# A change to a kernel

A Trainium2 kernel in Tile. Each change is traced through the code before it is run; then its result is given, and at the end why.

## The inputs

From the reference program:

~~~python
D_MODEL = 1024
BATCH = 1
SEQ = 256
DEPTH = 4
GRID_W = 64
CTX_LEN = 256
N_MIXERS = 3
EPS = 1e-6
N_HEADS = 16
QK_NOPE = 64
QK_ROPE = 32
V_DIM = 64
Q_LORA = 256
KV_LORA = 128
ROPE_THETA = 10000.0
Q_BLOCK = 128
CONV_W = 31
SHORT_W = 3
POS_EMB = 33
FILTER_FO = 64
DECAY_FAST = 0.3
DECAY_SLOW = 1.5
DECAY_TARGET = 1e-2
D_FF = 2816
FFN_CONV_W = 3
N_A = (DEPTH + 2) // 3
N_B = (DEPTH + 1) // 3
N_C = DEPTH // 3
kernel_name = 'hybrid_mla_conformer_hyena_dit'
F32 = jnp.float32
~~~

The reference program's inputs, by name, type and shape:

~~~text
x: float32 [1, 256, 1024]
c: float32 [1, 1024]
ctx: float32 [1, 256, 1024]
c_ctx: float32 [1024]
ada_w: float32 [4, 1024, 6144]
ada_b: float32 [4, 6144]
norm_mix: float32 [4, 1024]
norm_ffn: float32 [4, 1024]
mla_w_dq: float32 [2, 1024, 256]
mla_q_norm: float32 [2, 256]
mla_w_uq: float32 [2, 256, 1536]
mla_w_dkv: float32 [2, 1024, 160]
mla_kv_norm: float32 [2, 128]
mla_w_ukv: float32 [2, 128, 2048]
mla_qk_gain: float32 [2, 2, 96]
mla_w_o: float32 [2, 1024, 1024]
cf_w_pw1: float32 [1, 1024, 2048]
cf_b_pw1: float32 [1, 2048]
cf_w_dw: float32 [1, 31, 1024]
cf_b_dw: float32 [1, 1024]
cf_ln_g: float32 [1, 1024]
cf_ln_b: float32 [1, 1024]
cf_w_pw2: float32 [1, 1024, 1024]
cf_b_pw2: float32 [1, 1024]
hy_w_in: float32 [1, 1024, 3072]
hy_b_in: float32 [1, 3072]
hy_w_short: float32 [1, 3, 3072]
hy_b_short: float32 [1, 3072]
hy_f_w1: float32 [1, 33, 64]
hy_f_b1: float32 [1, 64]
hy_f_w2: float32 [1, 64, 64]
hy_f_b2: float32 [1, 64]
hy_f_w3: float32 [1, 64, 2048]
hy_sin_freq: float32 [1, 64]
hy_skip: float32 [1, 1024]
hy_w_out: float32 [1, 1024, 1024]
hy_b_out: float32 [1, 1024]
ffn_w_up: float32 [4, 1024, 5632]
ffn_w_dw: float32 [4, 3, 2816]
ffn_b_dw: float32 [4, 2816]
ffn_w_down: float32 [4, 2816, 1024]
~~~

## The kernel

This version passes the check below. Parts that the changes do not touch are left out, as marked.

~~~python
import math
from itertools import chain
from contextlib import ExitStack
import numpy as np
import concourse.bass as bass
import concourse.tile as tile
from concourse import mybir
from concourse._compat import with_exitstack
from concourse.masks import make_identity
F32 = mybir.dt.float32
F32R = mybir.dt.float32r
I32 = mybir.dt.int32
# ... lines 13 to 15 left out
P = 128
D = 1024
KT = D // P
T = 512
L = 256
# ... lines 21 to 23 left out
N_HEADS = 16
NOPE = 64
PE = 32
HD = NOPE + PE
HG = 4
NG = N_HEADS // HG
QL = 256
KVL = 128
CW = QL + KVL + PE
CONV_W = 31
CPAD = (CONV_W - 1) // 2
CGRP = ((0, 2), (2, 4), (4, 6), (6, 8))
CBLK = ((0, 113, 0, 98, 0), (83, 128, 98, 98, 15), (181, 75, 196, 60, 15))
# ... lines 37 to 41 left out
RAW = 4
RING = 4
WB = 11
# ... lines 45 to 50 left out
def r(ap):
    return ap.bitcast(F32R)
# ... lines 53 to 71 left out
def kernel_body(ctx: ExitStack, tc: tile.TileContext, xT, cT, cB, ada0, ada2, adaT1, adaT2, adaT3, prm, mlp, w_c, w_ug, w_o,
# ... lines 73 to 75 left out
    const = ctx.enter_context(tc.tile_pool(name="const", bufs=1))
    main = ctx.enter_context(tc.tile_pool(name="main", bufs=1))
    wp = ctx.enter_context(tc.tile_pool(name="wp", bufs=3))
    gp = ctx.enter_context(tc.tile_pool(name="gp", bufs=GB))
    sp = ctx.enter_context(tc.tile_pool(name="sp", bufs=4))
# ... lines 81 to 88 left out
    def e_tile(shape=None):
        return gp.tile(shape or [P, T], F32, tag="g", name="e")
    ident = const.tile([P, P], F32, name="ident")
# ... lines 92 to 111 left out
    def load_w(src, *sizes, act=True):
        raw = wp.tile([P, 2048], F32, tag="raw", name="raw", bufs=RAW)
        nc.sync.dma_start(out=raw[:, 0:sum(sizes)], in_=src)
        res, at = [], 0
        for n in sizes:
            hi = wp.tile([P, 1024], F32, tag="w", name="whi", bufs=WB)
            lo = hi[:, T:2 * T] if n <= T else wp.tile([P, 1024], F32, tag="w", name="wlo", bufs=WB)
            part = raw[:, at:at + n]
            flip[0] += 1
            if act or flip[0] % 2:
                nc.scalar.activation(out=r(hi[:, 0:n]), in_=part, func=AF.Copy)
            else:
                nc.vector.tensor_copy(out=r(hi[:, 0:n]), in_=part)
            nc.vector.tensor_tensor(out=r(lo[:, 0:n]), in0=part, in1=hi[:, 0:n], op=ALU.subtract)
            res.append((hi[:, 0:n], lo[:, 0:n]))
            at += n
        return res
    def load_pair(src, m=KT, act=True):
        return [both(t, lambda a: a.rearrange("p (k m) -> p k m", k=m)) for t in load_w(src, m * P, m * P, act=act)]
    def mm3(ps, a, b, start, stop):
        ah, al = a
        bh, bl = b
        nc.tensor.matmul(out=ps, lhsT=r(ah), rhs=r(bh), start=start, stop=False)
        nc.tensor.matmul(out=ps, lhsT=r(ah), rhs=r(bl), start=False, stop=False)
        nc.tensor.matmul(out=ps, lhsT=r(al), rhs=r(bh), start=False, stop=stop)
    def both(t, f):
        return f(t[0]), f(t[1])
    def stt(o, a, s, b, op0, op1, **kw):
        nc.vector.scalar_tensor_tensor(out=o, in0=a, scalar=s, in1=b, op0=op0, op1=op1, **kw)
    def split(hi, lo, src):
        nc.scalar.activation(out=r(hi), in_=src, func=AF.Copy)
        nc.vector.tensor_tensor(out=r(lo), in0=src, in1=hi, op=ALU.subtract)
    def rsqrt_seed(eng, v, n, tag):
        y = sp.tile([P, n], F32, tag=tag + "y", name="rsy", bufs=2)
        eng.tensor_scalar(out=y.bitcast(I32), in0=v.bitcast(I32), scalar1=-0.5, scalar2=SEED, op0=ALU.mult, op1=ALU.add)
        return y, sp.tile([P, n], F32, tag=tag + "u", name="rsu", bufs=2)
    def rsqrt(v, n, tag):
        y, u = rsqrt_seed(nc.vector, v, n, tag)
        t = sp.tile([P, n], F32, tag=tag + "t", name="rst", bufs=2)
        stt(u, v, -SEED_B, y, ALU.mult, ALU.mult)
        nc.vector.tensor_tensor(out=u, in0=u, in1=y, op=ALU.mult)
        stt(y, u, SEED_A, y, ALU.add, ALU.mult)
        nc.vector.tensor_tensor(out=u, in0=v, in1=y, op=ALU.mult)
        nc.vector.tensor_tensor(out=u, in0=u, in1=y, op=ALU.mult)
        nc.vector.tensor_scalar(out=t, in0=u, scalar1=0.375, scalar2=-1.25, op0=ALU.mult, op1=ALU.add)
        nc.vector.tensor_tensor(out=t, in0=t, in1=u, op=ALU.mult)
        stt(y, t, 1.875, y, ALU.add, ALU.mult)
# ... lines 159 to 161 left out
    def rsqrt_few(v, n, tag):
        y = sp.tile([P, n], F32, tag=tag + "y", name="rsy", bufs=2)
        nc.gpsimd.tensor_tensor(out=y, in0=v, in1=nhalf[:, 0:n], op=ALU.pow)
        return y
    def rsqrt_side(v, n, tag):
        eng = nc.gpsimd
        y, u = rsqrt_seed(eng, v, n, tag)
        t = sp.tile([P, n], F32, tag=tag + "t", name="rst", bufs=2)
        for i in range(2):
            eng.tensor_tensor(out=u, in0=y, in1=y, op=ALU.mult)
            eng.tensor_tensor(out=u, in0=u, in1=v, op=ALU.mult)
            if i == 0:
                eng.tensor_scalar(out=t, in0=u, scalar1=-SEED_B, scalar2=SEED_A, op0=ALU.mult, op1=ALU.add)
            else:
# ... lines 176 to 180 left out
    def warm(func, after):
        t = sp.tile([P, 1], F32, tag="warm", name="warm", bufs=2)
        nc.scalar.activation(out=t, in_=after, func=func)
    mods = {}
    def mod_tile(li):
        if li not in mods:
            mods[li] = main.tile([P, 48, 2], F32, tag="mod", name="mod", bufs=2)
        return mods[li]
    def ada_group(li, g, early=False):
        mod_tile(li)
        ps = pa.tile([P, T], F32, tag="ada", name="ada")
# ... lines 192 to 195 left out
                raws = [wp.tile([P, 2048], F32, tag="raw", name="raw", bufs=RAW)]
# ... lines 197 to 210 left out
    def settle():
        if not late:
            return
        li, g, sb = late.pop()
        tr = ps_tr()
# ... lines 216 to 224 left out
    def ada_side(li, src, o0):
# ... lines 226 to 231 left out
        for u in range(o0 // 2, 24):
            raw = wp.tile([P, 2048], F32, tag="raw", name="raw", bufs=RAW)
# ... lines 234 to 250 left out
    def fill(n=1):
        for _ in range(n):
            settle()
            if units[0] < cap[0] and next(filler[0], 1) is None:
                units[0] += 1
# ... lines 256 to 271 left out
    class Sq:
        def __init__(self, c0, eng=nc.gpsimd):
            self.c0, self.acc, self.n, self.parts, self.eng = c0, None, [0, 0], {}, eng
        def add(self, k, a, b):
            if self.acc is None:
                self.acc = e_tile()
            ss = range(a // L, b // L)
            n = self.n[ss[0]]
            t = e_tile() if n else self.acc
            nc.scalar.activation(out=t[:, a:b], in_=x[:, k, a:b], func=AF.Square)
            if 0 < n < KT - 1:
                self.eng.tensor_tensor(out=self.acc[:, a:b], in0=self.acc[:, a:b], in1=t[:, a:b], op=ALU.add)
            for s in ss:
                self.n[s] += 1
                if n == KT - 1:
                    self.parts[s] = (self.acc, t)
    HH = main.tile([P, KT, T], F32, name="hh")
    HL = main.tile([P, KT, T], F32, name="hl")
    class Norm:
        def __init__(self, li, which, sq):
            self.sq, self.li, self.c = sq, li, 24 * which
# ... lines 293 to 295 left out
        def sums(self, s):
            ps = ps_tr()
            for t in range(2):
                for i, q in enumerate(self.sq.parts[s]):
                    nc.tensor.matmul(out=ps[:, t:t + 1], lhsT=q[:, s * L + t * P:s * L + (t + 1) * P], rhs=ones[:, 0:1],
                                     start=i == 0, stop=i == 1)
            v = sp.tile([P, 2], F32, tag="tv", name="tv")
            nc.scalar.activation(out=v, in_=ps[:, 0:2], func=AF.Identity, scale=1.0 / D, bias=eps)
            y = rsqrt_few(v, 2, "n")
            self.y[s] = e_tile()
            for t in range(2):
                nc.scalar.activation(out=self.y[s][:, t * P:(t + 1) * P], in_=ident, func=AF.Copy, scale=y[:, t:t + 1])
        def spread(self, s):
            self.R[s] = ps_mm()
            nc.tensor.matmul(out=self.R[s][:, s * L:(s + 1) * L], lhsT=ones, rhs=self.y[s][:, 0:L], start=True, stop=True)
        def apply(self, s):
# ... lines 312 to 314 left out
            v = slice(s * L, (s + 1) * L)
            self.m = mods[self.li]
            if self.a is None:
                self.a = sp.tile([P, KT, 2], F32, tag="moda", name="moda")
                stt(self.a, self.m[:, self.c + 8:self.c + 16, :], 1.0, self.g.unsqueeze(2).to_broadcast([P, KT, 2]),
                    ALU.add, ALU.mult)
            hs = []
# ... lines 322 to 329 left out
    def update_x(li, which, o, ps, a, b, sq=None, bias=None):
        m = mods[li]
        src = ps
        if bias is not None:
            src = e_tile()
            nc.scalar.activation(out=src[:, a:b], in_=ps[:, a:b], func=AF.Identity, bias=bias)
        for s in range(a // L, b // L):
            v = slice(s * L, (s + 1) * L)
            stt(x[:, o, v], src[:, v], m[:, 24 * which + 16 + o, s:s + 1], x[:, o, v], ALU.mult, ALU.add)
        if sq is not None and b > sq.c0:
            sq.add(o, max(a, sq.c0), b)
    def unit(w, h, ps, a, b, at=None, during=None):
        n = w[0].shape[1]
        at = a if at is None else at
        for k in range(n):
# ... lines 345 to 351 stand in the diff
            for a in (0, L):
                for q in range(4):
                    unit(w[q], h, banks[q], a, a + L)
                    if a == 0:
                        mid(q)
                    upd(q, banks[q], a, a + L)
        for u in range(0 if mid is None else 2, 4 if nxt is None else 2):
            w = get(u)
            banks = [ps_mm(), ps_mm()]
# ... lines 361 to 366 stand in the diff
                if u:
                    unit(w[q], h, banks[q], c0, T)
                upd(2 * u + q, banks[q], c0, T)
            if after is not None:
                after()
        if nxt is None:
            return None
        w = get(2) + get(3)
        banks = [ps_mm() for _ in range(4)]
        for q in range(4):
            unit(w[q], h, banks[q], 0, L)
            upd(4 + q, banks[q], 0, L)
        settle()
        if after is step:
# ... lines 381 to 391 left out
    def head(nm, load, post, streams=(0, 1)):
# ... lines 393 to 405 left out
        ctx_v, lat_v = slice(0, L), slice(L, T)
# ... lines 407 to 417 left out
        else:
            for i in range(2):
                his(i, lat_v)
# ... lines 421 to 427 stand in the diff
            def nxt():
                cap[0] = 32
                need((24, 32, 32)[li])
# ... lines 431 to 437 stand in the diff
        if li == 3:
            c0 = L
            settle()
            nm = Norm(li, 1, nm)
            nm.sums(1)
            fill(2)
            nm.apply(1)
        else:
            c0 = 0
        h = (HH, HL)
        s0 = c0 // L
# ... lines 449 to 451 left out
        def post(j, pg, pu):
            t = e_tile()
            nc.scalar.activation(out=t[:, c0:T], in_=pg[:, c0:T], func=AF.Identity, bias=bd[:, li, j:j + 1],
                                 scale=wd[:, li, j, 1:2])
# ... lines 456 to 468 left out
        def down(gi):
            j0, j1 = GROUPS[gi]
            end = gi == len(GROUPS) - 1
            def upd(o, ps, p, q):
# ... lines 473 to 475 left out
            nxt = (lambda: Norm(li + 1, 0, nsq)) if end and li != layers[-1] else None
# ... lines 477 to 479 left out
        srcs = (adaT1, adaT2, adaT3)
# ... lines 481 to 498 left out
    def mla(li, nm):
        j = li // 3
        q0 = 0 if li < 3 else L
        qt = q0 // P
        h = (HH, HL)
        cps = [ps_mm() for _ in range(4)]
        w = []
        for u in range(2):
            w += [both(t, lambda a: a.rearrange("p (k c) -> p k c", k=2)) for t in load_w(w_c[j, u], 2 * CW, 2 * CW)]
        if li == layers[0]:
            spill()
        widths = ((0, QL), (QL, QL + KVL), (QL + KVL, CW))
# ... lines 511 to 540 stand in the diff
                tr = ps_tr()
                for t in range(2 * s, 2 * s + 2):
                    nc.tensor.transpose(out=tr[:, t * P:(t + 1) * P], in_=cn[t][:, i * P:(i + 1) * P], identity=ident)
                ch, cl = cT_[i]
# ... lines 545 to 565 stand in the diff
        for w in range(2):
            for c in range(2):
                nc.vector.tensor_tensor(out=rp[:, w, c], in0=ropet[:, c], in1=rowt[:, j, w, c].unsqueeze(1).to_broadcast([P, 2, PE]),
                                        op=ALU.mult)
        def rope_into(mul, dst, src, w, t, nh):
            if t < 2:
                mul(out=dst, in0=src, in1=rowt[:, j, w, 0].unsqueeze(1).to_broadcast([P, nh, PE]), op=ALU.mult)
                return
            sw = sp.tile([P, nh, PE], F32, tag="sw%d" % nh, name="sw", bufs=2)
            for hf in range(2):
                v = "p n (a h q) -> p n a h q"
                mul(
                    out=sw.rearrange(v, a=2, h=2)[:, :, :, hf, :],
                    in0=src.rearrange(v, a=2, h=2)[:, :, :, 1 - hf, :],
                    in1=rp[:, w, 1, t - 2].rearrange("p (a h q) -> p a h q", a=2, h=2)[:, :, hf, :].unsqueeze(1).to_broadcast([P, nh, 2, 8]),
                    op=ALU.mult)
            mul(out=dst, in0=src, in1=rp[:, w, 0, t - 2].unsqueeze(1).to_broadcast([P, nh, PE]), op=ALU.mult)
# ... lines 583 to 589 stand in the diff
            for t in range(4):
                o = (8 + t) * PE - NOPE
                nc.tensor.transpose(out=tr[0:HD, t * P:(t + 1) * P], in_=gt[:, o:o + HD], identity=ident)
            b = slice(NOPE, HD)
            kh, kl = KR[0]
            nc.scalar.activation(out=r(kh[b, :]), in_=tr[b, :], func=AF.Copy, scale=gc[b, 1:2])
            stt(r(kl[b, :]), tr[b, :], gc[b, 1:2], kh[b, :], ALU.mult, ALU.subtract)
            for i in range(1, RING):
                for c in range(2):
                    nc.scalar.activation(out=r(KR[i][c][b, :]), in_=KR[0][c][b, :], func=AF.Copy)
        Oh, Ol = HH, HL
        gc = sp.tile([P, 3], F32, tag="gc", name="gc", bufs=1)
        nc.vector.tensor_scalar(out=gc[:, 0:1], in0=col("gcol")[:, 2 * j:2 * j + 1], scalar1=float(HD) ** -0.5, scalar2=None,
                                op0=ALU.mult)
        nc.vector.tensor_copy(out=gc[:, 1:2], in_=col("gcol")[:, 2 * j + 1:2 * j + 2])
        nc.vector.tensor_copy(out=gc[NOPE:P, 2:3], in_=gc[0:NOPE, 1:2])
# ... lines 606 to 616 stand in the diff
                grp[g] = (st, {}, {}, vt)
            st, qr, kr, vv = grp[g]
            ps = ps_mm()
            mm3(ps, both(cT_[2], lambda a: a[:, t * P:(t + 1) * P]),
                wts[g][1], True, True)
            p4 = ps.rearrange("p (n c) -> p n c", n=HG)
# ... lines 623 to 633 stand in the diff
                    mm3(ps[:, 0:HG * HD], both(cT_[k], lambda a: a[:, t * P:(t + 1) * P]),
# ... lines 635 to 664 stand in the diff
            c = gc[0:dst[0].shape[0], w:w + 1] if rows == 0 else gc[rows:rows + dst[0].shape[0], 2:3]
            nc.scalar.activation(out=r(dst[0]), in_=src, func=AF.Copy, scale=c)
            stt(r(dst[1]), src, c, dst[0], ALU.mult, ALU.subtract)
        def stage_a(n):
            g, hh = divmod(n, HG)
            st, qr, kr, vv = grp[g]
            K = KR[n % RING], KR[(n + 1) % RING]
            for e in range(2):
                tr = ps_tr()
                for t in range(qt, 4):
                    nc.tensor.transpose(out=tr[0:HD, t * P:(t + 1) * P], in_=qr[t][:, hh + e, :], identity=ident)
                dst = [b[:, (n + e) % 4, 0:L] for b in h] if qt else (g_tile(), g_tile())
                QK[n + e] = [[b[0:HD, :] for b in dst], [b[0:HD, :] for b in K[e]]]
                take(QK[n + e][0], tr[0:HD, q0:T], 0, 0)
                if e == 0:
                    tr = ps_tr()
                    for t in range(4):
                        nc.tensor.transpose(out=tr[:, t * P:(t + 1) * P],
                                            in_=kr[t][:, hh:hh + 2, :].rearrange("p n c -> p (n c)"), identity=ident)
                    ktr = tr
                    take([b[0:NOPE, :] for b in K[0]], ktr[0:NOPE, :], 0, 1)
            take([b[0:NOPE, :] for b in K[1]], ktr[NOPE:P, :], NOPE, 1)
        SC = {}
        def scores(n, part):
            Q, K = QK[n]
            if part == 0:
                SC[n] = ({}, sp.tile([P, 4], F32, tag="mx", name="mx"), sp.tile([P, 4], F32, tag="sm", name="sm"))
            pr, mx, sm = SC[n]
            ps = ps_mm()
            if part < 2:
                t = 2 + part
                mm3(ps, both(Q, lambda a: a[:, (t - qt) * P:(t - qt + 1) * P]), K, True, True)
                nc.vector.tensor_reduce(out=mx[:, t:t + 1], in_=ps, axis=AX.X, op=ALU.max, negate=True)
                pr[t] = (ps, 0, T)
            else:
                for t in range(2):
                    mm3(ps[:, t * L:(t + 1) * L], both(Q, lambda a: a[:, t * P:(t + 1) * P]), both(K, lambda a: a[:, 0:L]), True, True)
                    pr[t] = (ps, t * L, (t + 1) * L)
                nc.vector.tensor_reduce(out=mx[:, 0:2], in_=two(ps), axis=AX.X, op=ALU.max, negate=True)
        def softmax(n):
            pr, mx, sm = SC.pop(n)
            prob = {}
            pc = g_tile() if qt == 0 else None
            for ts in ((2, 3), (0, 1))[0:2 - qt // 2]:
                a0, a1 = ts[0], ts[1] + 1
                for t in ts:
                    ps, a, b = pr[t]
                    prob[t] = pc[:, a:b] if t < 2 else g_tile()
                    nc.scalar.activation(out=prob[t], in_=ps[:, a:b], func=AF.Exp, bias=mx[:, t:t + 1],
                                         accum_out=sm[:, t:t + 1])
                nc.vector.reciprocal(out=sm[:, a0:a1], in_=sm[:, a0:a1])
                for t in ts:
                    eng = nc.gpsimd if t < 2 else nc.vector
                    eng.tensor_scalar(out=prob[t], in0=prob[t], scalar1=sm[:, t:t + 1], scalar2=None, op0=ALU.mult)
            PR[n] = prob
        PT = {}
        todo = [(2, 0, 4), (2, 1, 4)] + ([(0, 0, 2)] if qt == 0 else [])
        def flip_p(n, i):
            t0, k2, ks = todo[i]
            prob = PR[n]
            tr = ps_tr()
            for kk in range(2):
                for t in range(2):
                    nc.tensor.transpose(out=tr[:, (2 * kk + t) * P:(2 * kk + t + 1) * P],
                                        in_=prob[t0 + t][:, (2 * k2 + kk) * P:(2 * k2 + kk + 1) * P], identity=ident)
            th = g_tile()
            nc.scalar.activation(out=th, in_=tr, func=AF.Copy)
            PT[n, i] = th
        OP = {}
        def pv(n, i):
            if i == 0:
                OP[n] = ps_mm()
            pvps = OP[n]
            vv = grp[n // HG][3]
            t0, k2, ks = todo[i]
            cc = slice((t0 // 2) * L, (t0 // 2 + 1) * L)
            th = [PT.pop((n + e, i)) for e in range(2)]
            for kk in range(2):
                kx = 2 * k2 + kk
                for e in range(2):
                    b0 = e * NOPE
                    v0 = ((n + e) % HG) * NOPE
                    nc.tensor.matmul(out=pvps[b0:b0 + NOPE, cc], lhsT=vv[:, kx, v0:v0 + NOPE], rhs=th[e][:, kk * L:(kk + 1) * L],
                                     start=kx == 0, stop=kx == ks - 1)
            if i == len(todo) - 1:
                split(Oh[:, n // 2, q0:T], Ol[:, n // 2, q0:T], pvps[:, q0:T])
        def prepare(g, part):
# ... lines 752 to 787 stand in the diff
                    scores(n + lead, i)
                flip_p(n, i)
                m = n + lead + 1
                if i == 1 and m % 2 == 0 and m >= 4 and m < N_HEADS:
                    stage_a(m)
            if n + lead < N_HEADS:
                softmax(n + lead)
            if n % 2:
# ... lines 796 to 803 stand in the diff
        h = (HH, HL)
        b1 = col("cf_b1")
        raw = e_tile()
        nc.sync.dma_start(out=raw[:, 0:3 * P], in_=c_dft)
        dh, dl = g_tile(), g_tile()
        split(dh[:, 0:3 * P], dl[:, 0:3 * P], raw[:, 0:3 * P])
        brow = [e_tile(), e_tile()]
        KA = [[e_tile(), e_tile()] for _ in range(2)]
# ... lines 812 to 822 left out
        U, Y, VT, Z = [], {}, {}, {}
        nb = CBLK[1][3]
        def flip_in(g, s, b):
            c0, c1 = CGRP[g]
            w = (c1 - c0) * P
            t0, n = CBLK[b][0:2]
            ps = ps_tr()
            for c in range(c0, c1):
                nc.tensor.transpose(out=ps[0:n, (c - c0) * P:(c - c0 + 1) * P], in_=U[c][:, s * L + t0:s * L + t0 + n],
                                    identity=ident)
# ... lines 833 to 835 left out
        def freq(g, s, b):
            c0, c1 = CGRP[g]
# ... lines 838 to 850 left out
        def back(g, s, b):
            c0, c1 = CGRP[g]
# ... lines 853 to 858 left out
            stt(Y[hc, s, b][0:n, f0:f0 + w], ps[0:n, 0:w], 1.0, brow[hc][0:n, f0:f0 + w], ALU.mult, ALU.add,
                accum_out=ysum[0:n, 3 * s + b, g:g + 1])
# ... lines 861 to 863 left out
            junk = e_tile()
            nc.scalar.activation(out=junk[0:n, 0:w], in_=Y[hc, s, b][0:n, f0:f0 + w], func=AF.Square,
                                 bias=shift[0:n, i:i + 1], accum_out=vsum[0:n, i, g:g + 1])
        def layer_norm(s):
# ... lines 868 to 876 left out
            rs = rsqrt_few(var, 3, "cf")
# ... lines 878 to 934 left out
        ahead = {u: load_pair(w_p2[u]) for u in (0, 1)}
# ... lines 936 to 971 left out
        return proj_out(li, w_p2, h, 0, Sq(0), bias=col("cf_b2"), mid=mid, ahead=ahead)
# ... lines 973 to 996 left out
    def half_load(hc):
        w3, dec = [e_tile(), e_tile()], [e_tile(), e_tile()]
        raw = wp.tile([P, 2048], F32, tag="raw", name="fraw", bufs=RAW)
# ... lines 1000 to 1012 left out
        ps = ps_tr()
# ... lines 1014 to 1025 left out
        ps = ps_tr()
# ... lines 1027 to 1029 left out
    def spectra_half(hc, loaded):
        w3, dec, raw = loaded
# ... lines 1032 to 1034 left out
        fwd = lambda t, a, b: (fh[t][:, a:b], fl[t][:, a:b])
# ... lines 1036 to 1057 left out
        for fcol, w in ((0, 0), (1, 0), (2, 1), (3, 1)):
# ... lines 1059 to 1061 left out
            f2, im = fcol % 2, fcol // 2
# ... lines 1063 to 1066 left out
        ps = ps_mm()
# ... lines 1068 to 1078 left out
        v = slice(4 * hc, 4 * hc + 4)
# ... lines 1080 to 1082 left out
    def hyena(li, nm):
        h = (HH, HL)
        part = {}
        def keep(o, pa_, pb_):
            part[o] = (pa_, pb_)
# ... lines 1088 to 1095 stand in the diff
            kf = wp.tile([P, 2048], F32, tag="raw", name="kf", bufs=RAW)
            nc.sync.dma_start(out=kf, in_=kf_d[:, 2 * hc:2 * hc + 2, :].rearrange("p j c -> p (j c)"))
            kfs.append(kf.rearrange("p (j f i c) -> p j f i c", j=2, f=2, i=2))
        bi, ws, bs = col("hy_bin"), col("hy_w").rearrange("p (k w) -> p k w", w=3), col("hy_bs")
        mid = sp.tile([P, 24], F32, tag="mid", name="mid", bufs=1)
        nc.vector.tensor_tensor(out=mid, in0=bi, in1=ws[:, :, 1], op=ALU.mult)
        nc.vector.tensor_tensor(out=mid, in0=mid, in1=bs, op=ALU.add)
        def short(ps, i):
            t, a = e_tile(), e_tile()
            nc.scalar.activation(out=t, in_=ps, func=AF.Identity, bias=bi[:, i:i + 1])
            nc.scalar.activation(out=a, in_=ps, func=AF.Identity, scale=ws[:, i, 1:2], bias=mid[:, i:i + 1])
            t2, a2 = two(t), two(a)
            stt(a2[:, :, 1:L], t2[:, :, 0:L - 1], ws[:, i, 0:1], a2[:, :, 1:L], ALU.mult, ALU.add)
            stt(a2[:, :, 0:L - 1], t2[:, :, 1:L], ws[:, i, 2:3], a2[:, :, 0:L - 1], ALU.mult, ALU.add)
            return a
        def in_proj(w, i):
# ... lines 1112 to 1126 stand in the diff
            jj, s = divmod(m, 2)
            vt = VT[m]
# ... lines 1129 to 1137 stand in the diff
            nc.vector.tensor_tensor(out=t2[:, 0:L], in0=ps[:, 0:L], in1=kk[:, 1], op=ALU.mult)
            nc.vector.tensor_tensor(out=t2[:, L:T], in0=ps[:, L:T], in1=kk[:, 0], op=ALU.mult)
            nc.vector.tensor_tensor(out=t2[:, L:T], in0=t2[:, 0:L], in1=t2[:, L:T], op=ALU.subtract)
            nc.vector.tensor_tensor(out=t2[:, 0:L], in0=t1[:, 0:L], in1=t1[:, L:T], op=ALU.add)
            if f == 0:
                nc.gpsimd.tensor_copy(out=t2[0:1, :], in_=t1[0:1, :])
            Y[m, f] = (g_tile(), g_tile())
            split(Y[m, f][0], Y[m, f][1], t2)
        def back(m, c):
            jj, s = divmod(m, 2)
            o = 2 * jj + c
            ps = ps_mm()
            for f in range(2):
                for im in range(2):
# ... lines 1152 to 1156 left out
        def conv():
            for st in range(21):
# ... lines 1159 to 1163 left out
                if st >= 5:
                    back((st - 5) // 2, (st - 5) % 2)
                yield
        work = conv()
        for o in range(KT):
            if o >= 2:
                w = w_next if o == 2 else load(o, act=True)
                part[o] = []
                for i in range(2):
                    part[o].append(short(in_proj(w, i), 8 + 8 * i + o))
                    next(work, None)
            else:
# ... lines 1176 to 1181 stand in the diff
            nc.vector.tensor_tensor(out=V[o], in0=V[o], in1=x0.pop(o), op=ALU.mult)
            a, b = g_tile(), g_tile()
            split(a, b, V[o])
            zh.append(a)
            zl.append(b)
        for u in range(4):
            w = load_pair(w_hi0[u], act=True)
# ... lines 1189 to 1203 left out
        return proj_out(li, w_ho, (Cols(zh), Cols(zl)), 0, Sq(0), bias=col("hy_bo"))
# ... lines 1205 to 1208 left out
    with tc.manual_schedule(engines={mybir.EngineType.PE}):
# ... lines 1210 to 1212 left out
        sq = Sq(0, nc.vector)
# ... lines 1214 to 1241 left out
        for i, li in enumerate(layers):
# ... lines 1243 to 1252 left out
def _tables():
# ... lines 1254 to 1261 left out
    cos = np.stack([c, c], 2).reshape(L, PE)
    sin = np.stack([-s, s], 2).reshape(L, PE)
# ... lines 1264 to 1266 left out
    w = (f32(2.0 * math.pi) * np.arange(L, dtype=f32) / f32(L)).astype(f32)
    f = np.linspace(1e-4, bands - 1, bands, dtype=f32)
    fw = (w[:, None] * f[None, :]).astype(f32).astype(np.float64)
    z = np.concatenate([t.astype(np.float64), np.cos(fw), -np.sin(fw)], -1)
    ztab = z.T.astype(f32)
    lo, hi = math.log(1e-2) / 0.3, math.log(1e-2) / 1.5
    deltas = np.abs(np.linspace(lo, hi, D, dtype=f32))
    decay = np.exp((-t * deltas).astype(np.float64)).astype(f32)
    decay = decay.reshape(2, P, 2, T).transpose(1, 2, 0, 3).reshape(P, 2 * D)
    n = 2 * L
    th = 2.0 * np.pi * (np.outer(np.arange(L), np.arange(L)) % n) / n
    alt = 1.0 - 2.0 * (np.arange(L) % 2)
    fwd = np.zeros((L, n))
# ... lines 1280 to 1291 stand in the diff
    th = 2.0 * np.pi * (np.outer(np.arange(hf), np.arange(m)) % m) / m
    alt = 1.0 - 2.0 * (np.arange(m) % 2)
    c, s = np.cos(th), np.sin(th)
    sn = s.copy()
    sn[0] = alt
    g = np.concatenate([2.0 / m * c, 2.0 / m * s])
    g[0] = 1.0 / m
    g[hf] = alt / m
    c_dft = np.concatenate([np.concatenate([c, sn]).T, np.concatenate([sn, c]).T, g], 1).astype(f32)
    kk = np.arange(CONV_W) - CPAD
    tk = 2.0 * np.pi * (np.outer(kk, np.arange(hf)) % m) / m
    ca, sa = np.cos(tk), np.sin(tk)
    cn = ca.copy()
    cn[:, 0] = 1.0 - 2.0 * (kk % 2)
    c_k = np.concatenate([ca, cn, sa, -sa], 1).astype(f32)
    return rope, ztab, decay, dft, c_dft, c_k
def pack(i):
# ... lines 1309 to 1340 left out
    rope, ztab, decay, dft, c_dft, c_k = _tables()
# ... lines 1342 to 1390 left out
~~~

## The check

Each version is built for the chip and then run in the instruction-level simulator with its race detector on. The run must end, and the outputs must be finite and agree with the reference within bounds. A version can fail by a data race, a semaphore race, a deadlock, NaN or inf, wrong values, a read of memory that it has not written, or a refusal by the build. The simulator fills memory that was never written with NaN and refuses most reads of bytes that still belong to an earlier tile. Tile gives a tile its slot at its first write; tiles of one tag take their slots in the order in which the code first writes them, while other ready work may be reordered; a deadlock over slots is found when the kernel is built.

## Change 1, to the kernel above

~~~diff
--- before.py
+++ after.py
@@ -345,7 +345,7 @@
             mm3(ps[:, at:at + b - a], both(w, lambda t: t[:, k, :]), both(h, lambda t: t[:, k, a:b]), k == 0, k == n - 1)
             if during is not None and k == during[0]:
                 during[1]()
-    def tail(get, h, upd, nxt, c0, after=None, mid=None):
+    def tail(get, h, upd, nxt, c0, after=None, mid=None, inside=None):
         if mid is not None:
             w = get(0, act=True) + get(1, act=True)
             banks = [ps_mm() for _ in range(4)]
@@ -361,6 +361,8 @@
             if u == 0:
                 n = w[0][0].shape[1]
                 for k in range(n):
+                    if inside is not None and k == inside[0]:
+                        inside[1]()
                     for q in range(2):
                         mm3(banks[q][:, c0:T], both(w[q], lambda t: t[:, k, :]), both(h, lambda t: t[:, k, c0:T]), k == 0, k == n - 1)
             for q in range(2):
@@ -421,7 +423,7 @@
             for i in range(2):
                 los(i, lat_v)
                 post(i, *banks[i])
-    def proj_out(li, srcs, a, c0, sq, bias=None, mid=None, ahead={}):
+    def proj_out(li, srcs, a, c0, sq, bias=None, mid=None, ahead={}, inside=None):
         nxt = None
         if c0 == 0:
             need((24, 24, 32)[li])
@@ -431,7 +433,7 @@
                 return Norm(li, 1, sq)
         def upd(o, ps, p, q):
             update_x(li, 0, o, ps, p, q, sq, None if bias is None else bias[:, o:o + 1])
-        return tail(lambda u, **kw: ahead[u] if u in ahead else load_pair(srcs[u], **kw), a, upd, nxt, c0, fill, mid) or sq
+        return tail(lambda u, **kw: ahead[u] if u in ahead else load_pair(srcs[u], **kw), a, upd, nxt, c0, fill, mid, inside) or sq
     def two(ap):
         return ap.rearrange("p (s t) -> p s t", s=2)
     def ffn(li, nm):
@@ -511,30 +513,30 @@
         gains = [col("q_norm")[:, 2 * j:2 * j + 1], col("q_norm")[:, 2 * j + 1:2 * j + 2], col("kv_norm")[:, j:j + 1]]
         cn = [None] * 4
         cT_ = [(HH[:, 5 + i, :], HL[:, 5 + i, :]) for i in range(3)]
+        root = {}
         def squeeze(s):
-            ss = sp.tile([P, 6], F32, tag="css", name="css")
-            raw = [cps[2 * s], cps[2 * s + 1]]
-            if s and qt:
-                raw[1] = e_tile()
-                nc.vector.tensor_copy(out=raw[1][:, 0:CW], in_=cps[3][:, 0:CW])
+            ws = [(i, a, b) for i, (a, b) in enumerate(widths) if s or not qt or i]
+            nw, lo = len(ws), ws[0][1]
+            ss = sp.tile([P, 2 * nw], F32, tag="css%d" % nw, name="css")
             for t in range(2):
-                for i, (a, b) in enumerate(widths):
-                    junk, c = e_tile(), raw[t][:, a:b]
+                e = cn[2 * s + t] = e_tile()
+                if t:
+                    nc.vector.tensor_copy(out=e[:, lo:CW], in_=cps[2 * s + t][:, lo:CW])
+                else:
+                    nc.scalar.activation(out=e[:, lo:CW], in_=cps[2 * s + t][:, lo:CW], func=AF.Copy)
+            for t in range(2):
+                for y, (i, a, b) in enumerate(ws):
+                    junk, c, y = e_tile(), cn[2 * s + t][:, a:b], nw * t + y
                     if s and t and qt:
-                        stt(junk[:, a:b], c, 1.0 / (b - a), c, ALU.mult, ALU.mult, accum_out=ss[:, 3 * t + i:3 * t + i + 1])
+                        stt(junk[:, a:b], c, 1.0 / (b - a), c, ALU.mult, ALU.mult, accum_out=ss[:, y:y + 1])
                     else:
                         nc.scalar.activation(out=junk[:, a:b], in_=c, func=AF.Square, scale=(b - a) ** -0.5,
-                                             accum_out=ss[:, 3 * t + i:3 * t + i + 1])
+                                             accum_out=ss[:, y:y + 1])
             nc.gpsimd.tensor_scalar(out=ss, in0=ss, scalar1=EPS, scalar2=None, op0=ALU.add)
-            rs = rsqrt_few(ss, 6, "c")
+            rs = rsqrt_few(ss, 2 * nw, "c%d" % nw)
             for t in range(2):
-                e = cn[2 * s + t] = e_tile()
-                for i, (a, b) in enumerate(widths):
-                    c = rs[:, 3 * t + i:3 * t + i + 1]
-                    if s and t and qt:
-                        nc.vector.tensor_scalar(out=e[:, a:b], in0=raw[t][:, a:b], scalar1=c, scalar2=None, op0=ALU.mult)
-                    else:
-                        nc.scalar.activation(out=e[:, a:b], in_=raw[t][:, a:b], func=AF.Copy, scale=c)
+                for y, (i, a, b) in enumerate(ws):
+                    root[2 * s + t, i] = rs[:, nw * t + y:nw * t + y + 1]
         def turn(s):
             v = slice(s * L, (s + 1) * L)
             for i in ((2, 0, 1) if s or not qt else (2,)):
@@ -545,21 +547,22 @@
                 nc.scalar.activation(out=r(ch[:, v]), in_=tr[:, v], func=AF.Copy, scale=gains[i])
                 stt(r(cl[:, v]), tr[:, v], gains[i], ch[:, v], ALU.mult, ALU.subtract)
         for s in range(2):
+            cc = slice(0 if s or not qt else CW - L, CW)
             for k in range(KT):
                 for t in (2 * s, 2 * s + 1):
                     for c in range(2):
-                        nc.tensor.matmul(out=cps[t][:, 0:CW], lhsT=r(HH[:, k, t * P:(t + 1) * P]), rhs=r(w[k // 2][c][:, k % 2, :]),
+                        nc.tensor.matmul(out=cps[t][:, cc], lhsT=r(HH[:, k, t * P:(t + 1) * P]), rhs=r(w[k // 2][c][:, k % 2, cc]),
                                          start=k == 0 and c == 0, stop=False)
                 if s == 0 and k == 3:
                     nm.sums(1)
+                if s and k == 3:
+                    turn(0)
             for t in (2 * s, 2 * s + 1):
                 for k in range(KT):
-                    nc.tensor.matmul(out=cps[t][:, 0:CW], lhsT=r(HL[:, k, t * P:(t + 1) * P]), rhs=r(w[k // 2][0][:, k % 2, :]),
+                    nc.tensor.matmul(out=cps[t][:, cc], lhsT=r(HL[:, k, t * P:(t + 1) * P]), rhs=r(w[k // 2][0][:, k % 2, cc]),
                                      start=False, stop=k == KT - 1)
                 if t == 0:
                     nm.apply(1)
-            if s:
-                turn(0)
             squeeze(s)
         gt = g_tile()
         rp = gt[:, 0:8 * PE].rearrange("p (w c t e) -> p w c t e", w=2, c=2, t=2)
@@ -583,7 +586,9 @@
             mul(out=dst, in0=dst, in1=sw, op=ALU.add)
         kp = gt[:, 8 * PE:12 * PE].rearrange("p (t e) -> p t e", t=4)
         def k_rope(t):
-            rope_into(nc.vector.tensor_tensor, kp[:, t:t + 1, :], cn[t][:, QL + KVL:CW].unsqueeze(1), 1, t, 1)
+            kr_ = sp.tile([P, 1, PE], F32, tag="kpe", name="kpe", bufs=2)
+            nc.vector.tensor_scalar(out=kr_[:, 0, :], in0=cn[t][:, QL + KVL:CW], scalar1=root[t, 2], scalar2=None, op0=ALU.mult)
+            rope_into(nc.vector.tensor_tensor, kp[:, t:t + 1, :], kr_, 1, t, 1)
         KR = [(g_tile(), g_tile()) for _ in range(RING)]
         def k_turn():
             tr = ps_tr()
@@ -606,11 +611,10 @@
         grp = {}
         wts = {}
         def project(g, t):
-            if t == 0:
+            if g not in grp:
                 wkv, wq = load_w(w_ug[j, g], T, 2 * HG * HD)
                 wts[g] = (both(wq, lambda a: a.rearrange("p (k c) -> p k c", k=2)), wkv)
-            if t == 0:
-                st = sp.tile([P, 4, 3 * HG], F32, tag="hst", name="hst", bufs=2)
+                st = sp.tile([P, 4, 3 * HG], F32, tag="hst", name="hst", bufs=2 + qt // 2)
                 if qt:
                     nc.vector.memset(st[:, 0:qt, HG:3 * HG], 1.0)
                 vt = wp.tile([P, 4, L], F32, tag="w", name="vt", bufs=WB)
@@ -623,11 +627,12 @@
             if t % 2 == 0:
                 kr[t // 2, 0] = e_tile([P, 2, HG, NOPE])
             kr[t] = kr[t // 2, 0][:, t % 2]
-            nc.scalar.activation(out=kr[t], in_=p4[:, :, 0:NOPE], func=AF.Copy)
+            nc.scalar.activation(out=kr[t], in_=p4[:, :, 0:NOPE], func=AF.Copy, scale=root[t, 1])
             junk = e_tile([P, HG, NOPE])
-            nc.scalar.activation(out=junk, in_=p4[:, :, 0:NOPE], func=AF.Square)
+            nc.scalar.activation(out=junk, in_=p4[:, :, 0:NOPE], func=AF.Square, scale=root[t, 1])
             nc.vector.tensor_reduce(out=st[:, t, 0:HG], in_=junk, axis=AX.X, op=ALU.add)
-            nc.vector.tensor_copy(out=vv[:, t, :].rearrange("p (n c) -> p n c", n=HG), in_=p4[:, :, NOPE:2 * NOPE])
+            nc.vector.tensor_scalar(out=vv[:, t, :].rearrange("p (n c) -> p n c", n=HG), in0=p4[:, :, NOPE:2 * NOPE], scalar1=root[t, 1],
+                                    scalar2=None, op0=ALU.mult)
             if t >= qt:
                 ps = ps_mm()
                 for k in range(2):
@@ -635,30 +640,30 @@
                         both(wts[g][0], lambda a: a[:, k, :]), k == 0, k == 1)
                 p4 = ps[:, 0:HG * HD].rearrange("p (n c) -> p n c", n=HG)
                 qr[t] = e_tile([P, HG, HD])
-                nc.scalar.activation(out=qr[t], in_=p4, func=AF.Copy)
+                nc.scalar.activation(out=qr[t], in_=p4, func=AF.Copy, scale=root[t, 0])
                 junk = e_tile([P, HG, HD])
-                nc.scalar.activation(out=junk, in_=p4, func=AF.Square)
+                nc.scalar.activation(out=junk, in_=p4, func=AF.Square, scale=root[t, 0])
                 nc.vector.tensor_reduce(out=st[:, t, HG:2 * HG], in_=junk[:, :, 0:NOPE], axis=AX.X, op=ALU.add)
                 nc.vector.tensor_reduce(out=st[:, t, 2 * HG:3 * HG], in_=junk[:, :, NOPE:HD], axis=AX.X, op=ALU.add)
-        def normalize(g, part):
+        def normalize(g, t0, t1):
             st, qr, kr, vv = grp[g]
-            st = st[:, 2 * part:2 * part + 2, :]
+            st = st[:, t0:t1, :]
+            n = t1 - t0
             nc.vector.tensor_scalar(out=st[:, :, 0:2 * HG], in0=st[:, :, 0:2 * HG], scalar1=1.0 / NOPE, scalar2=EPS,
                                     op0=ALU.mult, op1=ALU.add)
             nc.vector.tensor_scalar(out=st[:, :, 2 * HG:3 * HG], in0=st[:, :, 2 * HG:3 * HG], scalar1=1.0 / PE, scalar2=EPS,
                                     op0=ALU.mult, op1=ALU.add)
-            hs = st
-            ry = (rsqrt if g == 0 else rsqrt_side)(hs.rearrange("p t n -> p (t n)"), 6 * HG, "h").rearrange("p (t n) -> p t n", t=2)
-            for t in (2 * part, 2 * part + 1):
+            ry = (rsqrt if g == 0 else rsqrt_side)(st.rearrange("p t n -> p (t n)"), 3 * HG * n, "h%d" % n).rearrange("p (t n) -> p t n", t=n)
+            for t in range(t0, t1):
                 mul = (nc.vector if g == 0 and (t % 2 == 0 or qt) else nc.gpsimd).tensor_tensor
-                kv_ = kr[t]
-                mul(out=kv_, in0=kv_, in1=ry[:, t % 2, 0:HG].unsqueeze(2).to_broadcast([P, HG, NOPE]), op=ALU.mult)
+                kv_, y = kr[t], ry[:, t - t0]
+                mul(out=kv_, in0=kv_, in1=y[:, 0:HG].unsqueeze(2).to_broadcast([P, HG, NOPE]), op=ALU.mult)
                 if t >= qt:
                     qv = qr[t][:, :, 0:NOPE]
-                    mul(out=qv, in0=qv, in1=ry[:, t % 2, HG:2 * HG].unsqueeze(2).to_broadcast([P, HG, NOPE]), op=ALU.mult)
+                    mul(out=qv, in0=qv, in1=y[:, HG:2 * HG].unsqueeze(2).to_broadcast([P, HG, NOPE]), op=ALU.mult)
                     xr = sp.tile([P, HG, PE], F32, tag="xr", name="xr", bufs=2)
                     mul(out=xr, in0=qr[t][:, :, NOPE:HD],
-                                            in1=ry[:, t % 2, 2 * HG:3 * HG].unsqueeze(2).to_broadcast([P, HG, PE]), op=ALU.mult)
+                                            in1=y[:, 2 * HG:3 * HG].unsqueeze(2).to_broadcast([P, HG, PE]), op=ALU.mult)
                     rope_into(mul, qr[t][:, :, NOPE:HD], xr, 0, t, HG)
         QK, PR = {}, {}
         def take(dst, src, rows, w):
@@ -752,36 +757,70 @@
             if g < NG:
                 for t in (2 * part, 2 * part + 1):
                     project(g, t)
-                normalize(g, part)
+                normalize(g, 2 * part, 2 * part + 2)
         np_ = len(todo)
+        lead = 3 if qt else 2
+        def early_heads():
+            for n in (0, 2):
+                stage_a(n)
+            for n in range(lead):
+                for i in range(np_):
+                    scores(n, i)
+                softmax(n)
+                if not qt and n == 0:
+                    prepare(1, 1)
+        if qt:
+            project(0, 0)
+            project(0, 1)
+            turn(1)
+            project(1, 0)
+            project(1, 1)
+            for t in (2, 3):
+                project(0, t)
+            normalize(0, 0, 4)
+            for t in range(4):
+                k_rope(t)
+            project(1, 2)
+            k_turn()
+            project(1, 3)
+            normalize(1, 0, 4)
+            early_heads()
+            prepare(2, 0)
+            prepare(2, 1)
+            for n in range(N_HEADS):
+                for i in range(np_):
+                    if n + lead < N_HEADS:
+                        scores(n + lead, i)
+                    flip_p(n, i)
+                if n + lead < N_HEADS:
+                    softmax(n + lead)
+                if n == 0:
+                    stage_a(4)
+                if n % 2:
+                    if n + 5 < N_HEADS:
+                        stage_a(n + 5)
+                else:
+                    if n:
+                        for i in range(np_):
+                            pv(n - 2, i)
+                    if n < 4:
+                        prepare(3, n // 2)
+            def last():
+                for i in range(np_):
+                    pv(N_HEADS - 2, i)
+            return proj_out(li, w_o[j], (Oh, Ol), q0, Sq(q0), inside=(4, last))
         for s in range(2):
             use(1)
             for t in (2 * s, 2 * s + 1):
                 k_rope(t)
             if s:
                 turn(s)
-                if qt:
-                    k_turn()
             prepare(0, s)
-        if not qt:
-            k_turn()
+        k_turn()
         use(1)
         prepare(1, 0)
-        if qt:
-            prepare(1, 1)
-        lead = 3 if qt else 2
-        if not qt:
-            fill(4)
-        for n in (0, 2):
-            stage_a(n)
-        for n in range(lead):
-            for i in range(np_):
-                scores(n, i)
-            softmax(n)
-            if not qt and n == 0:
-                prepare(1, 1)
-        if qt:
-            prepare(2, 0)
+        fill(4)
+        early_heads()
         for n in range(N_HEADS):
             for i in range(np_):
                 if n + lead < N_HEADS:
@@ -796,8 +835,7 @@
                 for i in range(np_):
                     pv(n - 1, i)
             else:
-                m = n + 2 if qt else n
-                prepare(m // HG + 2, m % HG // 2)
+                prepare(n // HG + 2, n % HG // 2)
             fill()
         return proj_out(li, w_o[j], (Oh, Ol), q0, Sq(q0))
     def conformer(li, nm):
@@ -1088,8 +1126,7 @@
         load = lambda o, **kw: load_pair(w_hi1[o], **kw)
         head(nm, load, keep)
         w_next = load(2, act=True)
-        df, di = load_w(dft, 1024, 1024)
-        fwd = both(df, lambda t: t.rearrange("p (k f) -> p k f", k=2))
+        fwd, di = load_w(dft[:, 1024:2560], 512, 1024)
         inv = both(di, lambda t: t.rearrange("p (k t) -> p k t", k=4))
         kfs = []
         for hc in range(2):
@@ -1112,15 +1149,14 @@
             ps = ps_mm()
             unit(w[i], h, ps, 0, T)
             return ps
-        V, VT, Y = [], {}, {}
+        V, VT, Y, PQ = [], {}, {}, {}
         skip = col("hy_skip")
         def flip_in(m):
             jj, s = divmod(m, 2)
             tr = ps_tr()
             for t in range(2):
                 for c in range(2):
-                    nc.tensor.transpose(out=tr[:, (2 * t + c) * P:(2 * t + c + 1) * P],
-                                        in_=V[2 * jj + c][:, s * L + t * P:s * L + (t + 1) * P], identity=ident)
+                    nc.tensor.transpose(out=tr[:, (2 * t + c) * P:(2 * t + c + 1) * P], in_=PQ[2 * jj + c][:, t, s, :], identity=ident)
             VT[m] = (g_tile(), g_tile())
             split(VT[m][0], VT[m][1], tr)
         def freq(m, f):
@@ -1129,9 +1165,8 @@
             ps = ps_mm()
             for im in range(2):
                 fc = 2 * im + f
-                for t in range(2):
-                    mm3(ps[:, im * L:(im + 1) * L], both(fwd, lambda a: a[:, t, fc * P:(fc + 1) * P]),
-                        both(vt, lambda a: a[:, t * L:(t + 1) * L]), t == 0, t == 1)
+                mm3(ps[:, im * L:(im + 1) * L], both(fwd, lambda a: a[:, fc * P:(fc + 1) * P]),
+                    both(vt, lambda a: a[:, im * L:(im + 1) * L]), True, True)
             t1, t2 = e_tile(), e_tile()
             kk = kfs[jj // 2][:, jj % 2, f]
             nc.vector.tensor_tensor(out=two(t1), in0=two(ps), in1=kk, op=ALU.mult)
@@ -1176,6 +1211,11 @@
                 part[o] = [short(part[o][i], 8 + 8 * i + o) for i in range(2)]
             V.append(g_tile())
             nc.vector.tensor_tensor(out=V[o], in0=part[o][1], in1=part[o][0], op=ALU.mult)
+            pq = e_tile()
+            PQ[o] = pq.rearrange("p (t s n) -> p t s n", t=2, s=2)
+            va = two(V[o])
+            for t, op in enumerate((ALU.add, ALU.subtract)):
+                nc.vector.tensor_tensor(out=PQ[o][:, t], in0=va[:, :, 0:P], in1=va[:, :, L - 1:P - 1:-1], op=op)
         zh, zl = [], []
         x0 = {}
         def gate(o):
@@ -1280,12 +1320,14 @@
     fwd[:, 0:L] = np.cos(th)
     fwd[:, L:n] = np.sin(th)
     fwd[:, L] = alt
-    inv_ = np.zeros((n, L))
-    inv_[0:L] = 2.0 / n * np.cos(th).T
+    th = np.pi * (np.outer(2 * np.arange(L) - (L - 1), np.arange(L)) % (2 * n)) / n
+    centred = np.concatenate([np.cos(th), np.sin(th)], 1)
+    centred[:, L] = alt
+    inv_ = 2.0 / n * centred.T
     inv_[0] = 1.0 / n
-    inv_[L:n] = -2.0 / n * np.sin(th).T
+    inv_[L:n] *= -1.0
     inv_[L] = alt / n
-    dft = np.concatenate([fwd.reshape(2, P, n).transpose(1, 0, 2).reshape(P, -1),
+    dft = np.concatenate([fwd.reshape(2, P, n).transpose(1, 0, 2).reshape(P, -1), centred[0:P],
                           inv_.reshape(4, P, L).transpose(1, 0, 2).reshape(P, -1)], 1).astype(f32)
     m = P
     hf = m // 2
~~~

### Trace

1. Hunks in order.
- `tail` and `proj_out` gain `inside`, a callback run at k == inside[0] of u == 0.
- `squeeze` copies PSUM into `cn` unnormalised and puts the inverse roots in `root`. Tags become css2/css3 and c2y/c3y.
- The `cps` matmuls take column range `cc`; `turn(0)` moves to k == 3 of s == 1.
- `k_rope` scales by root into new tag kpe.
- `project` applies root at PSUM evacuation; hst gets `bufs=2 + qt // 2`.
- `normalize` takes t0, t1, with tags h2/h4.
- The qt path (layer 3) is rescheduled, with the last `pv` inside the output projection.
- Hyena uses a half-length centred DFT on folded inputs `PQ`. The table grows to 2560 columns.

2. Are all columns that are read also written in layer 3, s=0? `cc = slice(CW - L, CW)` with CW=416 is 160:416. `ws` drops i=0, so lo=256 and `cn` holds 256:416. `turn(0)` handles only i=2, which reads cn columns 256:384. `k_rope` reads 384:416. Columns 0:256 are never read for t<2. For s=1, and for all of layer 0, the range is 0:416. Closed.

3. Does `root` match its consumers? The widths are 0 = q (0:256), 1 = kv (256:384), 2 = pe (384:416). The kr, vv and Square evacuations use root[t,1], the q ones root[t,0], and `k_rope` root[t,2]. root[0,0] and root[1,0] are absent in layer 3, but q work is under `if t >= qt`. The factor is per token and the gains per channel. Tokens are the output partitions of `project`, so a [P,1] scale is exact algebra. Square with scale y gives (yx)^2, the same statistic as before. Pointer scales are legal on ACT and DVE from PSUM, each instruction having one PSUM tensor input.

4. How long do the roots live? In layer 0 both squeezes use tag c3y, which has 2 buffers, and their tiles live through project(3,1) and project(3,3). That is two tiles in two slots with no third c3y writer in the layer. Layer 3 uses c2y once and c3y once. Closed. kpe has two slots, each dead after its `rope_into`.

5. Does the earlier `turn(0)` overwrite live HH? It writes HH/HL[:, 5..7, 0:256]. The s=0 matmuls, which read that half, are earlier in program order; those of s=1 read 256:512. `cn[0]` and `cn[1]` come from `squeeze(0)`, which needs only cps[0] and cps[1]. There is no cycle.

6. Layer 3 projections: project(0,0) needs cT_[2] at 0:128, from `turn(0)`. project(0,2) needs cT_[0..2] at 256:384, from `turn(1)`, which is issued before it. `if g not in grp` makes the tiles once, at t=0 of each group. `kr[t // 2, 0]` is made at t=0 and t=2 before the odd t. normalize(0,0,4) takes 3*4*4=48 columns viewed as (4,12). The q statistics of t=0,1 were set to 1.0 by the memset, so no NaN arises.

7. Is tag w (11 slots) enough? w_c used 8. Groups 0 and 1 hold 3 weights + 1 vt each, so 8. Group 2 adds 4 after group 0's three weights are dead. prepare(3) sees vt 0,1,2 plus 4 = 7. `get(0)` adds 4 to the remaining vt. Fits. Tag hst: a group's st dies after `normalize`, so at most two live, and two slots would do. The first `mla` asks for 2 and the later one for 3. Whether the pool accepts differing counts for one tag is not shown.

8. Do the head rings hold? Q uses (n+e)%4 and K uses RING=4. The early part stages heads 0-3 and scores 0-2. n=0 scores 3 and stages 4,5 into slots 0,1 (heads 0,1 scored). n=1 scores 4 and stages 6,7 over 2,3 (scored). n=5 scores 8 and stages 10,11 over 6,7, scored at n=3,4. n=9 stages 14,15; n=12 scores 15. Group 2 is ready before stage_a(8) at n=3, and group 3 at n=2 before stage_a(12) at n=7. Closed.

9. `pv`: n=2 runs pv(0), whose PT[0,i] and PT[1,i] exist; n=14 runs pv(12); `last` runs pv(14), writing Oh[:,7,L:T]. The projection reads k=0..3 before `last` and k=7 well after it, in program order, so the dependency is recorded. The bank is a third ps_mm beside two open groups; four were held at once elsewhere. Different tiles mean different banks, so `start` flags do not touch each other.

10. g slots in layer 3 at n=2: KR 8, probabilities of heads 2..5 8, PT of three heads 6, groups 2 and 3 8, temporaries about 2, so about 32. Layer 0 holds KR 8, Q tiles up to 8, probabilities 3 per head for three heads, PT 6, and 6 per group, which exceeds this. GB is left out, yet layer 0 sizes it higher.

11. Are the dropped `use` and `fill` needed in layer 3? The body of `use` is left out. `tail` still calls `fill` after each u, and ffn calls `settle` and `fill(2)`. `need` is indexed only by layers 0..2, and the side sources are adaT1..3, so layer 3's modulation is apparently complete before.

12. Does the folding match the basis? th is 2π(t-127.5)f/512. cos is even about 127.5, sin is odd, and alt[255-t] = -alt[t] is odd. `PQ[:,0]` is v[t]+v[255-t] and `PQ[:,1]` is the difference, since `L-1:P-1:-1` is 255 down to 128, 128 items. `freq` pairs im=0 with vt[:,0:256] (sum) and im=1 with 256:512 (difference). `flip_in` stored (2t+c)*P in just that order. The Nyquist slot sits in the difference side. Correct.

13. Inverse: rows are 2/n cos and -2/n sin of the same centred angle, row 0 = 1/n and row 256 = alt/n. The forward phase e^{iωc} cancels in the inverse while the filter spectrum stays uncentred. The row-0 copy from t1 still keeps DC and Nyquist real. Correct.

14. Table: 1024 + 512 + 1024 = 2560, and `dft[:, 1024:2560]` is 1536 ≤ 2048 in raw. Size 512 satisfies `n <= T`, so lo is hi[:,512:1024], disjoint. The old forward table stays at 0:1024 for `spectra_half`, whose load is left out, as is the DRAM shape.

15. PQ slots: about four live at once, since flips trail by about two outputs. V+PQ+VT+Y+parts reach the low thirties. This is below the layer 0 peak. PQ is computed before `back` alters V. The step of -1 is a legal VectorE pattern: the Trainium skill's performance rules name step ±1. Whether the slice syntax accepts it is not shown.

16. Weighing: no ordering, value or unwritten-read fault appears. The riskiest new access is the late write of Oh[:,7], closed by `inside=(4, last)` ahead of k=7. What remains is builder acceptance of the reversed slice, the hst count and hidden slot totals. The forecast is that it passes.

Verdict before the run: it passes the check (chance of passing: 80 in 100).

### Result

The version was refused by the build.

~~~text
AssertionError: In a pool, same tags must have the same bufs, align_bytes and offset, but bufs 3 != 2 or align_bytes 32 != 32 or offset None != None for hst
  line 1429, in kernel: kernel_body(tc, *args)
  line 1283, in kernel_body: nm = (mla, conformer, hyena)[li % 3](li, nm)
  line 773, in mla: project(0, 0)
  line 617, in project: st = sp.tile([P, 4, 3 * HG], F32, tag="hst", name="hst", bufs=2 + qt // 2)
~~~

## Trying a fix

Step 7 left this open. The message's requested 3 is `bufs=2 + qt // 2` in layer 3, where `qt` is 2; its recorded 2 is layer 0's request. The alignment and offset pairs agree. One count is needed, and two slots cover the live statistics.

~~~diff
--- before.py
+++ after.py
@@ -615,5 +615,5 @@
                 wkv, wq = load_w(w_ug[j, g], T, 2 * HG * HD)
                 wts[g] = (both(wq, lambda a: a.rearrange("p (k c) -> p k c", k=2)), wkv)
-                st = sp.tile([P, 4, 3 * HG], F32, tag="hst", name="hst", bufs=2 + qt // 2)
+                st = sp.tile([P, 4, 3 * HG], F32, tag="hst", name="hst", bufs=2)
                 if qt:
                     nc.vector.memset(st[:, 0:qt, HG:3 * HG], 1.0)
~~~

Both layers now ask for 2 slots. In layer 3, groups 0 and 1 fill them; group 2 reuses a slot only after `normalize(0, 0, 4)`, earlier in the code, and group 3 after `normalize(1, 0, 4)`, so no slot cycle arises. No space is added. The refusal came at layer 3's first `project`, so its later schedule is untested: the `g` slots and the late `pv` could still hide a fault. Passing remains likely. Chance of passing: 82 in 100.

The patched version was refused by the build.

~~~text
ValueError: Not enough space for pool "sp" with 7.09375 kb per partition, max_allocated=0 in MemoryType.SB. There was 6.3125 kb per partition left
  Pool allocated at kernel.py:80
  line 1429, in kernel: kernel_body(tc, *args)
~~~

### A second try, on top of the first

The first fault is gone; its refusal hid this one. Pool `sp` asks for 7.09375 kb where 6.3125 kb remain: 800 bytes too much. The change split old tags by width. Layer 3's 48-column `h4` needs three tags of two 192-byte slots, 1152 bytes, beside 576 for `h2`. Padded to 32 bytes, the second `css` and `c` tags add 128 and 64, and `kpe` two 128-byte slots, 256. That totals 1600. Setting off most is `"h%d" % n`. A repair must recover 800 bytes. One tag takes its widest tile's size, so single `h`, `css` and `c` tags recover 768; `kpe` sharing the equally shaped `sw1` slots recovers 256. The joined four-tile `normalize` and the schedule stay.

~~~diff
--- before.py
+++ after.py
@@ -518,5 +518,5 @@
             ws = [(i, a, b) for i, (a, b) in enumerate(widths) if s or not qt or i]
             nw, lo = len(ws), ws[0][1]
-            ss = sp.tile([P, 2 * nw], F32, tag="css%d" % nw, name="css")
+            ss = sp.tile([P, 2 * nw], F32, tag="css", name="css")
             for t in range(2):
                 e = cn[2 * s + t] = e_tile()
@@ -534,5 +534,5 @@
                                              accum_out=ss[:, y:y + 1])
             nc.gpsimd.tensor_scalar(out=ss, in0=ss, scalar1=EPS, scalar2=None, op0=ALU.add)
-            rs = rsqrt_few(ss, 2 * nw, "c%d" % nw)
+            rs = rsqrt_few(ss, 2 * nw, "c")
             for t in range(2):
                 for y, (i, a, b) in enumerate(ws):
@@ -587,5 +587,5 @@
         kp = gt[:, 8 * PE:12 * PE].rearrange("p (t e) -> p t e", t=4)
         def k_rope(t):
-            kr_ = sp.tile([P, 1, PE], F32, tag="kpe", name="kpe", bufs=2)
+            kr_ = sp.tile([P, 1, PE], F32, tag="sw1", name="kpe", bufs=2)
             nc.vector.tensor_scalar(out=kr_[:, 0, :], in0=cn[t][:, QL + KVL:CW], scalar1=root[t, 2], scalar2=None, op0=ALU.mult)
             rope_into(nc.vector.tensor_tensor, kp[:, t:t + 1, :], kr_, 1, t, 1)
@@ -654,5 +654,5 @@
             nc.vector.tensor_scalar(out=st[:, :, 2 * HG:3 * HG], in0=st[:, :, 2 * HG:3 * HG], scalar1=1.0 / PE, scalar2=EPS,
                                     op0=ALU.mult, op1=ALU.add)
-            ry = (rsqrt if g == 0 else rsqrt_side)(st.rearrange("p t n -> p (t n)"), 3 * HG * n, "h%d" % n).rearrange("p (t n) -> p t n", t=n)
+            ry = (rsqrt if g == 0 else rsqrt_side)(st.rearrange("p t n -> p (t n)"), 3 * HG * n, "h").rearrange("p (t n) -> p t n", t=n)
             for t in range(t0, t1):
                 mul = (nc.vector if g == 0 and (t % 2 == 0 or qt) else nc.gpsimd).tensor_tensor
~~~

The patch recovers 1024 bytes against 800, leaving 224. Each `mla` writes only two root tiles for two `cy` slots. In `k_rope` at most `kr_` and one `sw` are live, filling both `sw1` slots, with every earlier reader on VectorE. Shared `h` slots wait only on earlier `normalize` calls, so no cycle shows. A later fault in the allocation of left-out parts, such as the `g` slots, or in the simulation could still appear. Chance of passing: 80 in 100.

The patched version passed the check.

The run confirms both repairs together for the check; the patched version was not run on a chip. The patch cures both refusals and keeps the new schedule and the joined `normalize`. It gives up the third `hst` slot and the separate slots for `h`, `css`, `c` and `kpe`. The byte counts follow from the printed shapes.

## Why change 1 failed

Two rules decide. One tag in one pool has one slot count, as the first message states. The literal `bufs=2` protected `hst` in both layers before the change.

The second rule is space: a tag costs its slots times its widest tile, and each new tag string adds a set of slots for the whole pool, even if a single layer uses it. Before the change `css`, `c` and `h` each had one width, and `kpe` did not exist.

On a chip. The build refuses this version, so no program exists and nothing reaches a chip.

The trace in hindsight. Step 7 computed both slot counts, 2 and 3, and left open whether the pool accepts them. Step 16 listed that remainder and still forecast a pass, so a disagreement already worked out was weighed as small. Step 7's finding that two slots would do also showed that the larger count was not needed, and the patched version bears that out.

The second fault was open to the same reading. Step 1 listed the new tags `css2`, `css3`, `h2`, `h4`, `c2y` and `c3y`, and step 4 followed the lifetimes of `c2y`, `c3y` and `kpe`. No step added up the bytes that these tags put into `sp`. Step 10 weighed the slots of `g` and step 7 those of `w`, but whether slots are free at each moment does not answer whether the pool fits. The count of layer 3's 48 columns in step 6 was the number to carry into that sum.

To carry over. When a change gives a tile a new `bufs` or `tag`, as a literal or as an expression, evaluate it at every call that reaches the pool, across layers too. Differing counts for one tag are refused by the build, and each new tag adds its own slots to the pool's size, so add up their bytes.
